# A change to a kernel

A Trainium2 kernel in raw Bass. Each change is traced through the code before it is run; then its result is given, and at the end why.

## The inputs

From the reference program:

~~~python
D_MODEL = 2048
BATCH = 1
SEQ = 256
DEPTH = 1
MIX_WIDTH = D_MODEL
HGRN_HEADS = 8
HGRN_KDIM = 128
HGRN_VDIM = MIX_WIDTH // 2 // HGRN_HEADS
HGRN_CHUNK = 64
ATTN_HEADS = 8
ATTN_HEAD_DIM = MIX_WIDTH // 2 // ATTN_HEADS
IDX_HEADS = 16
IDX_DIM = 64
DSA_TOPK = 256
DSA_QBLOCK = 64
N_MEM = 256
CROSS_HEADS = 4
CROSS_HEAD_DIM = 128
CROSS_WIDTH = CROSS_HEADS * CROSS_HEAD_DIM
D_FF = 4 * D_MODEL
EPS = 1e-6
HG_K = HGRN_HEADS * HGRN_KDIM
HG_V = HGRN_HEADS * HGRN_VDIM
ATT_W = ATTN_HEADS * ATTN_HEAD_DIM
SPLIT_SIZES = (HG_K, HG_K, HG_V, HG_V, ATT_W, ATT_W, ATT_W, IDX_HEADS * IDX_DIM, IDX_DIM, IDX_HEADS)
SPLIT_POINTS = tuple(int(p) for p in np.cumsum(SPLIT_SIZES)[:-1])
IN_WIDTH = int(sum(SPLIT_SIZES))
OUT_WIDTH = HG_V + ATT_W
DEPTH_2 = 2
MEM_LEN = 256
HEAD_DIM = 128
MIX_W = D_MODEL
MEM_HEADS = 4
MEM_W = MEM_HEADS * HEAD_DIM
POOL_W = MIX_W - MEM_W
POOL_WINDOWS = (2, 4, 8, 16)
POOL_GROUPS = len(POOL_WINDOWS)
POOL_GC = POOL_W // POOL_GROUPS
def setup_inputs(seed=0):
    out = dict(first_inputs(seed))
    for name, value in second_inputs(seed + 1).items():
        if name != "x":
            out[name + "_2"] = value
    return out
def setup_inputs(seed=0):
    import zlib
    import numpy as np
    out = dict(_drawn_inputs(seed))
    spreads = {}
    factors = {'hgrn_lb_logits': 8.0,
     'hgrn_onorm': 5.572,
     'attn_qnorm': 8.0,
     'attn_knorm': 8.0,
     'norm_cross': 8.0,
     'mem_norm': 8.0,
     'xq_norm': 8.0,
     'xk_norm': 8.0,
     'norm_mlp': 3.155,
     'norm_g_2': 2.871,
     'mem_norm_g_2': 8.0,
     'a_pool_scale_2': 4.517,
     'kv_norm_g_2': 8.0,
     'cmp_pe_2': 6.907}
    for name, (base, spread) in spreads.items():
        noise = np.random.default_rng([zlib.crc32(name.encode()), seed]).standard_normal(out[name].shape)
        drawn = base * np.exp(spread * noise) if base else spread * noise
        out[name] = __import__('jax').numpy.asarray(drawn.astype(out[name].dtype))
    for name, factor in factors.items():
        out[name] = (out[name] * factor).astype(out[name].dtype)
    return out
~~~

## The kernel

This version passes the check below. Parts that the changes do not touch are left out, as marked.

~~~python
from contextlib import ExitStack
import concourse.bass as bass
from concourse import mybir
F32 = mybir.dt.float32
I32 = mybir.dt.int32
F32R = mybir.dt.float32r
ALU = mybir.AluOpType
ACT = mybir.ActivationFunctionType
AX = mybir.AxisListType.X
P = 128
D = 2048
KT = D // P
T = 256
# ... lines 14 to 20 left out
UNITS = 4
# ... lines 22 to 39 left out
class Gemm:
    def __init__(self, b0, blocks, g0, groups, rows, width):
        self.b0, self.blocks, self.g0, self.groups, self.rows, self.width = b0, blocks, g0, groups, rows, width
        self.units = 8 * blocks // groups
    def made(self, n=0):
        return 8 * self.b0 + self.units * (n + 1)
    def unit(self, u):
        half = (self.rows + 1) // 2
        return (0, half) if u % 2 == 0 else (half, self.rows - half)
def plan_stream():
    order = [("hgrn_qf", 4, 4), ("hgrn_v", 2, 2), ("gate_q_k", 6, 6), ("idx_q", 2, 2), ("idx_tail", 1, 1, 4, 80),
             ("attn_v", 2, 2), ("cross_k", 1, 1), ("cross_v", 1, 1),
             ("mem_k0", 1, 1), ("mem_v0", 1, 1), ("mix_out", 4, 4),
             ("cross_q", 1, 1), ("mem_k1", 1, 1), ("mem_v1", 1, 1), ("cross_out", 1, 4),
# ... lines 54 to 61 stand in the diff
        plan[name] = Gemm(b, blocks, g, groups, *(shape or (4, 512)))
        b += blocks
        g += groups
    return plan
def build_program(nc, a):
    PLAN = plan_stream()
    ctx = ExitStack()
    with ctx:
# ... lines 70 to 80 left out
        w_high = sb("w_high", [P, UNITS, CHUNK // 2], F32R)
        w_low = sb("w_low", [P, UNITS, CHUNK // 2], F32R)
# ... lines 83 to 85 left out
        ones = sb("ones", [P, P])
# ... lines 87 to 104 left out
        bank = [ctx.enter_context(nc.psum_tensor(f"bank{i}", [P, 512], F32)) for i in range(8)]
        landed = [sem(f"landed{i}") for i in range(RING)]
        units_used = sem("units_used")
        high_ready = sem("high_ready")
        low_ready = sem("low_ready")
        evacuated = sem("evacuated")
# ... lines 111 to 129 left out
        norm_folded = sem("norm_folded")
        norm_sums = sem("norm_sums")
        norm_root = sem("norm_root")
        x_ready = sem("x_ready")
# ... lines 134 to 243 left out
        def blocks(c):
# ... lines 245 to 308 left out
        def units_of(*names):
            return [(name, k) for name in names for k in range(8 * PLAN[name].blocks)]
# ... lines 311 to 313 left out
        BESIDE_MEM0 = units_of("pool_in")[:16]
# ... lines 315 to 318 left out
        TURN_UNITS = 2
        TRAIL = 2
        LEAD_FROM = (0, 0, 0, 1, 2, 3, 4, 5, 6)
        EARLY_LEAD_FROM = tuple(range(9))
        FIRST_LEAD_FROM = (0, 1, 4, 5, 6, 7, 8, 9, 10)
        MLP_SUMS_AT = 9
# ... lines 325 to 331 stand in the diff
        ROPE_NEEDED = {NSA[0]: 6, NSA[1]: len(ROPE_TURNS)}
        HEADS_NORMED = {**{DSA[2 * n]: 5 + n for n in range(4)}, CROSS[0]: 10, CROSS[2]: 12}
        SILU_STEP = 46
# ... lines 335 to 339 left out
        BESIDE_INDEX = units_of("attn_v")
        BESIDE_MIX_HEADS = units_of("cross_k", "cross_v")
        BESIDE_DSA = units_of("mem_k0", "mem_v0")
        BESIDE_CROSS = units_of("mem_k1", "mem_v1")
        CROSS_HEADS = 12
        CROSS_Y = 8
        BESIDE_CHAINS = ("gate_q_k", "idx_q", "attn_v", "cross_k", "cross_v", "mem_k0", "mem_v0", "cross_q", "mem_k1",
                         "mem_v1", "pool_zm", "nsa_zq", "nsa_qm", "nsa_zm")
        TOKENS_FIRST = ("attn_v", "cross_v", "mem_v0", "mem_v1")
        NEW_ROWS = {"cross_k": 8, "mem_k0": 16, "mem_k1": 24}
        NEW_OPERAND = {"nsa_gate": "nsa"}
        BESIDE_NSA = units_of("nsa_zq", "nsa_qm", "nsa_zm")
        @block.sync
        def _(sp):
# ... lines 354 to 367 left out
            def stream(name, source):
                g = PLAN[name]
                def block_of(n, b, more):
# ... lines 371 to 377 stand in the diff
                        dst = ring[:, j, 0:g.rows * g.width].rearrange("p (k n) -> p k n", k=g.rows)
                        sp.dma_start(dst, source(n, j)).then_inc(landed[j], 16)
                        if g.b0 == 0 and isinstance(n, int) and n == 0 and j == 0:
                            sp.dma_start(tokens[:, :, FIRST_COLS:D], x_rows[:, :, FIRST_COLS:D]).then_inc(tokens_rest_in, 16)
                        if g.b0 == 0 and isinstance(n, int) and n == 0 and j == 1:
# ... lines 383 to 389 stand in the diff
                    with sp.Fori(0, g.blocks - peel) as i:
                        block_of(i + peel, g.b0 + peel, i * 8)
            def columns(w, col0):
# ... lines 393 to 395 left out
            stream("hgrn_qf", columns(w_in, 0))
            stream("hgrn_v", columns(w_in, 2048))
            stream("gate_q_k", columns(w_in, 3072))
            stream("idx_q", columns(w_in, 7168))
            w_in3 = w_in.rearrange("(k p) n -> p k n", p=P)
            stream("idx_tail", lambda n, j: w_in3[:, 4 * j:4 * j + 4, 8192:8272])
# ... lines 402 to 404 left out
            stream("attn_v", columns(w_in, 6144))
            load_memory()
            w_mem = a["w_mem_kv_2"].rearrange("l k n -> (l k) n")
            stream("cross_k", columns(a["wk_x"].rearrange("l k n -> (l k) n"), 0))
# ... lines 409 to 411 left out
            stream("cross_v", columns(a["wv_x"].rearrange("l k n -> (l k) n"), 0))
            stream("mem_k0", columns(w_mem[0:D, :], 0))
            stream("mem_v0", columns(w_mem[0:D, :], 512))
            stream("mix_out", columns(a["w_out"].rearrange("l k n -> (l k) n"), 0))
            stream("cross_q", columns(a["wq_x"].rearrange("l k n -> (l k) n"), 0))
            stream("mem_k1", columns(w_mem[D:2 * D, :], 0))
            stream("mem_v1", columns(w_mem[D:2 * D, :], 512))
            wo3 = a["wo_x"].rearrange("l (k p) n -> p (l k) n", p=P)
            stream("cross_out", lambda n, j: wo3[:, :, 512 * j:512 * j + 512])
            w_up = a["w_up"].rearrange("l k n -> (l k) n")
            w_down = a["w_down"].rearrange("l k n -> (l k) n")
            for part in range(4):
                stream(f"up{part}", columns(w_up, part * FF_PART))
                stream(f"down{part}", columns(w_down[part * FF_PART:(part + 1) * FF_PART, :], 0))
# ... lines 426 to 429 left out
            stream("pool_qm", columns(w_a, 3072))
            stream("pool_zm", columns(w_a, 3584))
            stream("pool_in", columns(w_a, 0))
            w_pool = a["a_w_pool_2"].rearrange("l g (k p) n -> p (l g) k n", p=P)
            stream("pool_mix", lambda n, j: w_pool[:, j, :, :])
            w_out2 = a["w_out_2"].rearrange("l k n -> (l k) n")
            out0_part = columns(w_out2[0:D, :], 0)
            stream("out0", lambda n, j: out0_part(n, GATED_FIRST[j]))
            w_kv = a["w_kv_2"]
            stream("cmp_kv", columns(w_kv, 0))
            stream("sel_k", columns(w_kv, 1024))
            stream("sel_v", columns(w_kv, 1536))
            stream("win_k", columns(w_kv, 2048))
# ... lines 443 to 452 stand in the diff
            stream("nsa_zm", columns(w_b, 3620))
            sp.wait_ge(h_turned, 8)
            sp.wait_ge(x_ready, x_made["nsa"] + 4)
            sp.dma_start(final_gain, spread(a["final_g_2"].rearrange("(o n) -> o n", o=1), 0, P)).then_inc(final_gain_in, 16)
            stream("out1", columns(w_out2[D:2 * D, :], 0))
# ... lines 458 to 464 left out
        def _(pool):
            count = [0]
            def then(ins):
                count[0] += 1
                ins.then_inc(pool_order, 1)
                pool.wait_ge(pool_order, count[0])
# ... lines 471 to 475 left out
            pool.memset(ones[:, :], 1.0)
# ... lines 477 to 499 left out
            def low_parts(name):
                g = PLAN[name]
                pieces = 4 if name in BESIDE_CHAINS else 2
                if name in HID:
                    pool.wait_ge(low_ready, 8 * g.b0)
                    pool.sem_inc(low_ready, 8)
                    return
                def block_of(b, more, more_blocks=False):
                    for u in range(8):
# ... lines 509 to 513 left out
                        pool.wait_ge(high_ready, 8 * b + u + 1 + more)
# ... lines 515 to 520 left out
                peel = g.blocks if g.blocks < 3 else int(g.b0 == 0)
# ... lines 522 to 529 left out
        def _(pe):
# ... lines 531 to 537 left out
            def accumulate(out, w, x, start, stop, tokens_first=False):
                (wh, wl), (xh, xl) = w, x
                for n, (a_, b_) in enumerate(((wh, xh), (wh, xl), (wl, xh))):
                    lhs, rhs = (b_, a_) if tokens_first else (a_, b_)
                    mm = pe.matmul(out, lhs, rhs, start=start and n == 0, stop=stop and n == 2,
                                   skip_group_check=True)
                return mm
            def features_unit(g, b, u, pair, x, first, of, more=0):
                pe.wait_ge(low_ready, 8 * b + u + 1 + more)
                wh, wl = parts(u, g)
                r0, rows = g.unit(u)
# ... lines 549 to 555 left out
                mm.then_inc(units_used, 1)
            def tokens_unit(g, b, u, pair, x, first, of, more=0):
                pe.wait_ge(low_ready, 8 * b + u + 1 + more)
                wh, wl = parts(u, g)
                r0, rows = g.unit(u)
# ... lines 561 to 567 left out
                mm.then_inc(units_used, 1)
            def narrow_unit(g, b, u, pair, x, first, of):
                pe.wait_ge(low_ready, 8 * b + u + 1)
                wh, wl = parts(u, g)
                r0, rows = g.unit(u)
                for k in range(rows):
                    kt = first + r0 + k
                    mm = accumulate(pair[0][0:g.width, 0:T], (wh[:, k, :], wl[:, k, :]), x(kt),
                                    start=(kt == 0), stop=(kt == of - 1))
# ... lines 577 to 583 stand in the diff
                    for u in range(8):
                        if sums and made is not None and 8 * n + u == sums_at:
                            sums()
                        if wait and u % 2 == 0:
                            pe.wait_ge(ready, made + u // 2 + 1)
                        unit(g, g.b0 + n, u, pair_of(g.g0 + n), x, 4 * (u // 2), KT, more)
                peel = g.blocks if g.blocks < 4 else (begun if made is None else 2)
                for n in range(begun, peel):
                    block_of(n, 0, 0, made is not None and n == 0)
                if peel < g.blocks:
                    with pe.Fori(0, (g.blocks - peel) // 2) as i:
                        for q in range(2):
                            block_of(peel + q, i * 16, i * 2, False)
# ... lines 597 to 620 left out
            pe.wait_ge(tokens_in, 16)
            for n in range(2):
                turn_row(n)
# ... lines 624 to 637 stand in the diff
                pe.wait_ge(head_squares, n + 1)
                if n >= BATCH:
                    pe.wait_ge(head_logs, n - BATCH + 1)
                pe.matmul(bank[4 + n % BATCH][:, :], ones[:, :], head_sq[:, n % 2, :], start=True, stop=True)\
                  .then_inc(head_sums, 1)
            def scores(n):
                it = items[n]
                if n >= 2 and items[n - 2].mask is None:
                    pe.wait_ge(exp_ready, n - 1)
                elif n >= 2:
# ... lines 648 to 668 left out
            def weigh_values(n):
# ... lines 670 to 676 left out
                if it.widths == CMP:
                    mm = pe.matmul(o, it.v[0:N_CMP, :], pT[0:N_CMP, P:3 * P], start=it.first, stop=it.last,
                                   skip_group_check=True)
                else:
                    pe.matmul(o, it.v[:, 0, :], pT[:, P:3 * P], start=it.first, stop=False, skip_group_check=True)
                    if it.widths == FULL:
                        pe.matmul(o[:, 0:P], it.v[:, 1, :], pT[:, 0:P], start=False, stop=False,
                                  skip_group_check=True)
                    mm = pe.matmul(o[:, P:T], it.v[:, 1, :], pT[:, 3 * P:4 * P], start=False, stop=it.last,
                                   skip_group_check=True)
                mm.then_inc(values_summed, 1)
            def one_unit(name, k):
                g, n, u = PLAN[name], k // 8, k % 8
                if u == 0:
                    group_free(g.g0 + n)
                if name in NEW_ROWS and n == 0:
                    pe.wait_ge(rows_kept, NEW_ROWS[name] + u + 1)
                if name in NEW_OPERAND and n == 0 and u % 2 == 0:
                    pe.wait_ge(x_ready, x_made[NEW_OPERAND[name]] + u // 2 + 1)
                unit = tokens_unit if name in TOKENS_FIRST else narrow_unit if name == "nsa_gate" else features_unit
                unit(g, g.b0 + n, u, pair_of(g.g0 + n), operand, 4 * (u // 2), KT)
# ... lines 698 to 705 left out
            def attend(which, units=(), trail=()):
                for n, beside in enumerate(side_by_side(units, len(which) + LAG + 1)):
# ... lines 708 to 715 left out
                    if which[0] + n == MEM1[0]:
                        pe.wait_ge(evacuated, PLAN["nsa_qm"].g0 + 1)
# ... lines 718 to 773 left out
            def hgrn_out(m):
                if m >= 2:
                    pe.wait_ge(hg_done, m - 1)
                for h in range(2):
# ... lines 778 to 780 left out
                    pe.matmul(o[:, 0:P], v[:, 0, :], hg_diag[:, 2 * n, :], start=(h == 0), stop=False,
                              skip_group_check=True)
                    pe.matmul(o[:, P:T], v[:, 1, :], hg_diag[:, 2 * n + 1, :], start=False, stop=False,
                              skip_group_check=True)
                    mm = pe.matmul(o[:, P:T], v[:, 0, :], hg_cross[:, n, :], start=False, stop=True,
                                   skip_group_check=True)
                mm.then_inc(hg_out, 1)
            def hgrn_sum(m):
# ... lines 789 to 791 left out
                pe.matmul(bank[5][:, :], ones[:, :], hg_osq, start=True, stop=True).then_inc(hg_sum, 1)
# ... lines 793 to 825 left out
            def heads(pairs, units):
                for first, steps in batches(pairs, units):
                    for k, beside in enumerate(steps):
                        for name, u in beside:
                            one_unit(name, u)
# ... lines 831 to 834 left out
            def turned_memory(units, scaled, begun=0):
                pe.wait_ge(rows_scaled, scaled)
                for n in range(KT // 2):
                    if n >= begun:
                        turn_row(n)
                    for name, u in units[LEAD_FROM[n]:LEAD_FROM[n + 1]]:
                        one_unit(name, u)
# ... lines 842 to 846 left out
            product("mix_out", features_unit, operand, made=x_made["mix_y"])
            g = PLAN["cross_q"]
            group_free(g.g0)
# ... lines 850 to 856 stand in the diff
                    turn_row(u - 5)
            turned_memory(BESIDE_CROSS, 2, 2)
            heads(CROSS_PAIRS, BESIDE_CROSS[LEAD:CROSS_HEADS])
            attend(CROSS, BESIDE_CROSS[CROSS_HEADS:-TRAIL], BESIDE_CROSS[-TRAIL:])
            g = PLAN["cross_out"]
            pe.wait_ge(x_ready, x_made["cross_y"] + 1)
            for u in range(8):
                if u % 2 == 0:
                    group_free(g.g0 + u // 2)
                features_unit(g, g.b0, u, pair_of(g.g0 + u // 2), lambda kt: operand(CROSS_Y + kt), 0, 4)
            def add_down_rows(j, pair):
                for f in range(4):
                    for h in range(TH):
                        col = (f % 2) * T + h * P
                        pe.matmul(pair[f // 2][:, col:col + P], down_rows[:, h, (4 * j + f) * P:(4 * j + f) * P + P],
                                  ident[:, :], start=False, stop=False, skip_group_check=True)
# ... lines 873 to 890 left out
            for part in range(4):
                g = PLAN[f"up{part}"]
                for n in range(4):
                    group_free(g.g0 + n)
                    for u in range(8):
                        if part == 0 and n == 0 and u % 2 == 0:
                            pe.wait_ge(x_ready, x_made["mlp"] + u // 2 + 1)
# ... lines 898 to 917 left out
            product("pool_qm", features_unit, operand, made=x_made["pool"], sums=norm_sum)
            product("pool_zm", features_unit, operand)
            pe.wait_ge(evacuated, PLAN["pool_zm"].g0)
            attend(MEM0, BESIDE_MEM0)
            product("pool_in", features_unit, operand, begun=2)
            g = PLAN["pool_mix"]
            for u in range(8):
                j = u // 2
                if u % 2 == 0:
                    group_free(g.g0 + j)
                    pe.wait_ge(x_ready, x_made["pooled"] + j + 1)
                features_unit(g, g.b0, u, pair_of(g.g0 + j),
                              lambda kt: (x_high[:, 3 * j + kt, :], x_low[:, 3 * j + kt, :]), 0, 3)
            product("out0", features_unit, lambda kt: operand(4 * GATED_FIRST[kt // 4] + kt % 4), made=x_made["pool_y"])
            product("cmp_kv", features_unit, operand, made=x_made["kv"], sums=lambda: norm_sum(columns=True))
# ... lines 933 to 941 left out
            pe.matmul(bank[5][0:ROT, 0:T], ones[0:1, 0:ROT], rstd[0:1, 0, 0:T], start=True, stop=True)
            pe.matmul(bank[6][0:ROT, 0:2], inv_row[0:1, :], ones[0:1, 0:2], start=True, stop=True)\
              .then_inc(rope_pos, 1)
            product("sel_k", features_unit, operand)
            product("sel_v", tokens_unit, operand)
# ... lines 947 to 950 left out
            product("win_k", features_unit, operand)
            product("win_v", tokens_unit, operand)
            pe.wait_ge(evacuated, PLAN["win_v"].g0)
# ... lines 954 to 959 stand in the diff
                hid = bank[2 * (g.g0 % 2)][0:4 * N_CMP, 0:g.width]
                for u in range(8):
                    if u % 2 == 0:
                        pe.wait_ge(landed[u // 2], 16 * (g.b0 + 1))
                    for k in range(4):
                        l = 4 * u + k
                        at = (l % 8) * g.width
                        mm = pe.matmul(hid, blocks(c)[:, l, :], ring[:, u // 2, at:at + g.width], start=(l == 0),
                                       stop=(l == CMP_LEN - 1))
                    mm.then_inc(units_used, 1)
# ... lines 970 to 978 left out
            def second_layer():
# ... lines 980 to 982 left out
                for kv in range(4):
                    for m in range(2):
                        mm = pe.matmul(bank[5][0:N_CMP, kv * P:kv * P + P],
                                       hidT[:, 1, m, kv * N_CMP:kv * N_CMP + N_CMP], cmp_w2[:, 1, m, :],
                                       start=(kv == 0 and m == 0), stop=(m == 1), skip_group_check=True)
# ... lines 988 to 991 left out
            def swap_queries(n):
                pe.wait_ge(evacuated, PLAN["nsa_q"].g0 + n // 2 + 1)
                swap_halves(proj[0:ROT, 24 + 2 * n:26 + 2 * n, :], 2 * T)
            def turn_gates():
                pe.wait_ge(evacuated, PLAN["nsa_gate"].g0 + 1)
# ... lines 997 to 1000 left out
            def turn_h(i):
                pe.wait_ge(evacuated, PLAN["out0"].g0 + 4)
# ... lines 1003 to 1007 left out
                                      ident[:, :])
                mm.then_inc(h_turned, 1)
# ... lines 1010 to 1016 stand in the diff
                if n in H_TURN_AFTER:
                    turn_h(H_TURN_AFTER.index(n))
            pe.wait_ge(h_kept, 8)
            attend(range(NSA[0], MEM1[-1] + 1), BESIDE_NSA[ROPED:-TRAIL], BESIDE_NSA[-TRAIL:])
            product("out1", tokens_unit, operand, made=x_made["nsa_y"])
        @block.scalar
        def _(act):
            count = [0]
            def then(ins):
                count[0] += 1
                ins.then_inc(act_order, 1)
                act.wait_ge(act_order, count[0])
            made = [0]
            gemm_of = {b: g for g in PLAN.values() for b in range(g.b0, g.b0 + g.blocks)}
            last_unit = 8 * len(gemm_of)
            def high_unit(g, b, u, more=0):
                r0, rows = g.unit(u)
                n = rows * g.width
                if u % 2 == 0:
# ... lines 1036 to 1041 stand in the diff
                   .then_inc(high_ready, 1)
            def high(count):
# ... lines 1044 to 1050 stand in the diff
                    high(8 - begun)
                    turns, first = g.blocks - 2, 12
                if root:
                    high(sums_at - 2 - TURN_UNITS)
                    root()
                    high(10 - sums_at)
                    turns, first = g.blocks - 2, 12
                if turns >= 2:
                    with act.Fori(0, turns) as i:
                        for u in range(first, first + 8):
                            high_unit(g, g.b0 + u // 8, u % 8, i * 8)
                    made[0] += 8 * turns
                else:
                    high(8 * max(turns, 0))
                if turns >= 0 and not but_last:
                    high(8)
# ... lines 1067 to 1072 left out
            def square(c, squares):
                act.activation(squares[:, c * 1024:c * 1024 + 1024], flat_h(4 * c), ACT.Square).then_inc(norm_squares, 1)
# ... lines 1075 to 1079 left out
            def norm_turn(name, slot, cols, squares=scratch, freed=0, begun=0):
                g = PLAN[name]
                high_parts(name, but_last=True, begun=begun)
                for u in range(8):
# ... lines 1084 to 1086 left out
                    elif u == 0:
# ... lines 1088 to 1096 left out
            def root(columns=False):
# ... lines 1098 to 1182 left out
            def attend(which, units=()):
                first, end = which[0], which[-1] + 1
                for k, beside in enumerate(side_by_side(units, len(which) + LAG + 1)):
# ... lines 1186 to 1191 left out
                    if n == SILU_STEP:
                        act.wait_ge(evacuated, PLAN["nsa_qm"].g0)
# ... lines 1194 to 1226 left out
            high(20 - made[0] + 8 * PLAN["hgrn_v"].b0)
# ... lines 1228 to 1231 left out
            high_parts("idx_tail")
# ... lines 1233 to 1246 left out
            for n, beside in enumerate(side_by_side(BESIDE_INDEX, HGRN_OUT_STEPS + IDX_STEPS)):
# ... lines 1248 to 1260 left out
            rows_high_parts(G_MEM)
            heads(MIX_PAIRS, BESIDE_MIX_HEADS[LEAD:], MIX_PAIRS[0], MIX_PAIRS[BATCH])
            rows_high_parts(G_M2A, late=MIX_PAIRS[BATCH:])
# ... lines 1264 to 1272 stand in the diff
            attend(CROSS, BESIDE_CROSS[CROSS_HEADS:-TRAIL])
            high(TRAIL)
            g = PLAN["cross_out"].g0
            high_parts("cross_out", but_last=True)
# ... lines 1277 to 1285 left out
            high(TURN_UNITS)
# ... lines 1287 to 1289 left out
            for part in range(4):
                high_parts(f"up{part}", None if part else lambda: root(columns=True), sums_at=MLP_SUMS_AT)
                if part < 3:
                    high_parts(f"down{part}")
            norm_turn("down3", 0, G_2A)
            high_parts("pool_qm", root)
            high_parts("pool_zm")
# ... lines 1297 to 1306 left out
            def high_pooled(n):
                act.wait_ge(units_used, 8 * (PLAN["pool_in"].b0 + 5) + (3 * n + 2) // 2 + 1)
# ... lines 1309 to 1312 left out
            for n, units in enumerate((1, 2, 1, 2)):
                high_pooled(n)
                high(units)
            act.wait_ge(units_used, PLAN["pool_in"].made(5))
# ... lines 1317 to 1323 left out
            norm_turn("out0", 1, G_KV, freed=2, begun=4)
            high_parts("cmp_kv", lambda: root(columns=True))
# ... lines 1326 to 1330 left out
            high_parts("win_k")
            for u in range(8):
                if u < UNITS:
                    high(1)
# ... lines 1335 to 1351 stand in the diff
                           ACT.Copy).then_inc(hid_act, 1)
            high(1)
            act.wait_ge(gates_turned, 1)
# ... lines 1355 to 1357 left out
            for i, n in enumerate(H_TURN_AFTER):
# ... lines 1359 to 1364 left out
            high(ROPED)
            attend(range(NSA[0], MEM1[-1] + 1), BESIDE_NSA[ROPED:-TRAIL])
            def high_y(c):
                act.wait_ge(y_gated, c + 1)
                act.wait_ge(units_used, 8 * PLAN["nsa_zm"].b0 + 2 * c + 2)
# ... lines 1370 to 1406 left out
        def _(dve):
            count = [0]
            def then(ins):
                count[0] += 1
                ins.then_inc(dve_order, 1)
                dve.wait_ge(dve_order, count[0])
            def read_out(g, q, i, put):
                n = g.g0 + q
                dve.wait_ge(units_used, i * (2 * g.units) + g.made(q))
# ... lines 1416 to 1456 left out
            def residual_group(name, j):
                g = PLAN[name]
                dve.wait_ge(units_used, g.made(j))
                for c in range(2):
                    h = hT[:, 4 * j + 2 * c:4 * j + 2 * c + 2, :].rearrange("p a t -> p (a t)")
                    last = dve.tensor_tensor(h, bank[2 * ((g.g0 + j) % 2) + c][:, :], h, ALU.add)
                last.then_inc(evacuated, 1)
            def residual(name):
                g = PLAN[name]
                dve.wait_ge(evacuated, g.g0)
                with dve.Fori(0, 2) as i:
                    for q in range(2):
                        n = g.g0 + q
                        dve.wait_ge(units_used, i * (2 * g.units) + g.made(q))
                        for c in range(2):
                            h = hT[:, bass.ds(i * 8 + (4 * q + 2 * c), 2), :].rearrange("p a t -> p (a t)")
                            last = dve.tensor_tensor(h, bank[2 * (n % 2) + c][:, :], h, ALU.add)
# ... lines 1474 to 1479 left out
            def split_tile_group(t, c, n):
                split(pair_tile(t, n), flat(x_high, n * c, n), flat(x_low, n * c, n)).then_inc(x_ready, 1)
# ... lines 1482 to 1491 left out
            def fold_three(squares):
                dve.wait_ge(norm_squares, 4 * normed[0] + 3)
                for c in (1, 2):
                    then(dve.tensor_tensor(squares[:, 0:1024], squares[:, 0:1024],
# ... lines 1496 to 1503 stand in the diff
                fold_last(squares)
            def residual_and_operand(name, slot, cols, squares=scratch, begun=0):
                g = PLAN[name]
                dve.wait_ge(evacuated, g.g0)
                for j in range(begun, 3):
                    residual_group(name, j)
                for p in range(6):
                    last = h_low_parts(slot, cols, 2 * p, 2)
                    if p % 2:
                        last.then_inc(x_ready, 1)
                residual_group(name, 3)
                fold_three(squares)
                h_low_parts(slot, cols, 12, 4).then_inc(x_ready, 1)
                fold_last(squares)
# ... lines 1518 to 1526 left out
            def square_rows(n):
                dve.wait_ge(tokens_in, 16 * (n + 2))
                for h in range(TH):
                    last = dve.tensor_tensor_reduce(pair_tile(48 + 8 * h, 8), tokens[:, h, :], tokens[:, h, :], 1.0, 0.0,
                                                    ALU.mult, ALU.add, tok_rstd[:, h:h + 1])
                last.then_inc(rows_squared, 1)
            turned = [0]
            def operand_rows(name, cols, keep_h=False, after={}):
                for n in range(KT // 2):
# ... lines 1536 to 1546 left out
                    if n % 2:
                        dve.wait_ge(rows_kept, turned[0])
                        dve.sem_inc(x_ready, 1)
# ... lines 1550 to 1633 left out
            def first_low(u):
                dve.wait_ge(high_ready, u + 1)
# ... lines 1636 to 1693 left out
            for step in range(HG_STEPS):
# ... lines 1695 to 1709 left out
                else:
# ... lines 1711 to 1717 left out
                    dve.tensor_tensor(dec[:, :, 0, :], dec[:, :, 0, :], total(1), ALU.add).then_inc(hg_exp, 1)
# ... lines 1719 to 1742 left out
            dve.wait_ge(units_used, g.made())
# ... lines 1744 to 1806 left out
            for c in range(4):
                if c == 2:
                    read_out_ended(BESIDE_DSA[-TRAIL:], places)
                dve.wait_ge(units_used, 8 * PLAN["mem_v0"].b0 + 2 * c + 2)
# ... lines 1811 to 1817 left out
            dve.wait_ge(units_used, 8 * PLAN["mem_v1"].b0 + CROSS_Y // 2 + 2)
            split(pair_tile(28, 4), flat(x_high, CROSS_Y, 4), flat(x_low, CROSS_Y, 4)).then_inc(x_ready, 1)
# ... lines 1820 to 1824 left out
            h_low_parts(0, G_MLP, 0, 4).then_inc(x_ready, 1)
            residual_group("cross_out", 2)
            h_low_parts(0, G_MLP, 4, 4).then_inc(x_ready, 1)
            residual_group("cross_out", 3)
            h_low_parts(0, G_MLP, 8, 4).then_inc(x_ready, 1)
            fold_three(scratch)
            h_low_parts(0, G_MLP, 12, 4).then_inc(x_ready, 1)
            fold_last(scratch)
            scale_known()
            dve.sem_inc(hidden_ready, 1)
            for part in range(4):
                g = PLAN[f"up{part}"]
                for q in range(4):
                    n = 4 * part + q
                    dve.wait_ge(hidden_ready, n + 1)
                    dve.wait_ge(units_used, g.made(q))
# ... lines 1841 to 1907 left out
            dve.sem_inc(windows_done, 1)
            def low_split(t, x, n):
                splits[0] += 1
                dve.wait_ge(split_high, splits[0])
                dve.tensor_tensor(flat(x_low, x, n), pair_tile(t, n), flat(x_high, x, n), ALU.subtract).then_inc(x_ready, 1)
# ... lines 1913 to 1917 left out
            for j in range(4):
                g = PLAN["pool_mix"].g0 + j
                dve.wait_ge(silu_ready, 2 + (3 * j + 2) // 4)
                dve.wait_ge(units_used, PLAN["pool_mix"].made(j))
# ... lines 1922 to 1932 left out
            def rotate(n):
# ... lines 1934 to 1949 left out
                dve.tensor_tensor(x, a_, b_, ALU.add).then_inc(rope_done, 1)
            def rope_angles():
# ... lines 1952 to 1956 left out
                then(dve.tensor_scalar(turns, ang, 0.15915494309189535, 12582912.0, ALU.mult, ALU.add))
                then(dve.tensor_scalar(turns, turns, 12582912.0, None, ALU.subtract))
                for part in TWO_PI_PARTS:
                    then(dve.scalar_tensor_tensor(out=ang, in0=turns, scalar=-part, in1=ang, op0=ALU.mult, op1=ALU.add))
# ... lines 1961 to 1963 left out
            def build_blocks(c):
                dve.wait_ge(evacuated, PLAN["cmp_kv"].g0 + c + 1)
                for kv in range(4):
                    z = proj[:, 4 * c + kv, :].rearrange("p (m r) -> p r m", r=CMP_STRIDE)
                    for half in range(2):
                        l = slice(CMP_STRIDE * half, CMP_STRIDE * half + CMP_STRIDE)
                        last = dve.tensor_tensor(blocks(c)[:, l, kv * N_CMP:kv * N_CMP + N_CMP],
                                                 z[:, :, half:half + N_CMP],
                                                 spread(pe_cols[:, c, l].rearrange("p (l n) -> p l n", n=1), 2, N_CMP),
                                                 ALU.add)
                last.then_inc(blocks_built, 1)
            def hidden_read(c):
                dve.wait_ge(hid_act, c + 1)
                dve.sem_inc(evacuated, 1)
# ... lines 1978 to 1991 left out
            for p in range(8):
                last = h_low_parts(0, G_2B, 2 * p, 2)
                if p % 2:
                    last.then_inc(x_ready, 1)
# ... lines 1996 to 2007 stand in the diff
                              ALU.mult).then_inc(cmp_ready, 1)
            dve.wait_ge(cmp_ready, 1)
            g, queries = PLAN["nsa_q"], scaled_tiles(24)
# ... lines 2011 to 2018 left out
            places = {"nsa_zq": scaled_tiles(36), "nsa_qm": scaled_tiles(48), "nsa_zm": scaled_tiles(52)}
# ... lines 2020 to 2023 left out
            def low_y(c):
                dve.wait_ge(y_high, c + 1)
                dve.tensor_tensor(flat(x_low, 4 * c, 4), pair_tile(NSA_Y[c][0], 4), flat(x_high, 4 * c, 4), ALU.subtract)\
                   .then_inc(x_ready, 1)
# ... lines 2028 to 2030 left out
            attend(range(NSA[0], MEM1[-1] + 1), BESIDE_NSA[ROPED:-TRAIL], places,
# ... lines 2032 to 2035 left out
            read_out_ended(BESIDE_NSA[-TRAIL:], places)
# ... lines 2037 to 2041 left out
            for j in range(4):
                g, cols = PLAN["out1"], slice(512 * j, 512 * j + 512)
                if j < 3:
                    read_out(g, j, 0,
                             lambda n, c, b: dve.tensor_tensor(tokens[:, c, cols], b[:, :], tokens[:, c, cols], ALU.add))
                    dve.wait_ge(evacuated, g.g0 + j + 1)
                else:
                    dve.wait_ge(units_used, g.made(j))
# ... lines 2050 to 2061 left out
            dve.tensor_reduce(final_mean, final_sums, AX, ALU.add).then_inc(final_summed, 1)
# ... lines 2063 to 2089 left out
~~~

## The check

Each version is built for the chip and then run in the instruction-level simulator with its race detector on. The run must end, and the outputs must be finite and agree with the reference within bounds. A version can fail by a data race, a semaphore race, a deadlock, NaN or inf, wrong values, a read of memory that it has not written, or a refusal by the build. The simulator fills memory that was never written with NaN and refuses most reads of bytes that still belong to an earlier tile.

## Change 1, to the kernel above

~~~diff
--- before.py
+++ after.py
@@ -54,8 +54,7 @@
              *((f"{side}{part}", 4, 4) for part in range(4) for side in ("up", "down")),
              ("pool_qm", 1, 1), ("pool_zm", 1, 1), ("pool_in", 6, 6), ("pool_mix", 1, 4, 3, 384), ("out0", 4, 4),
              ("cmp_kv", 2, 2), ("sel_k", 1, 1), ("sel_v", 1, 1), ("win_k", 1, 1), ("win_v", 1, 1),
-             ("cmp_hid_k", 1, 1, 8, 256), ("cmp_hid_v", 1, 1, 8, 256),
-             ("nsa_gate", 1, 1, 4, 36), ("nsa_q", 3, 3), ("nsa_zq", 3, 3), ("nsa_qm", 1, 1), ("nsa_zm", 1, 1),
+             ("cmp_hid_k", 1, 1, 8, 256), ("nsa_gate", 1, 1, 4, 36), ("cmp_hid_v", 1, 1, 8, 256), ("nsa_q", 3, 3), ("nsa_zq", 3, 3), ("nsa_qm", 1, 1), ("nsa_zm", 1, 1),
              ("out1", 4, 4)]
     plan, b, g = {}, 0, 0
     for name, blocks, groups, *shape in order:
@@ -325,7 +324,7 @@
         TURN_AT = 2
         ROPED = 2
         HID = ("cmp_hid_k", "cmp_hid_v")
-        FROM_RING = ("cmp_hid_v", "nsa_gate")
+        FROM_RING = ("nsa_gate", "nsa_q")
         NSA_Y = ((24, 36), (28, 40), (32, 44), (48, 52))
         H_TURN_AFTER = (11, 13, 14, 16, 18, 20, 21, 22)
         IDX_SQUARE_STEP, IDX_ROOT_STEP = 10, 14
@@ -371,7 +370,7 @@
                     for j in range(4):
                         need = 8 * b + 2 * j - 2 * RING + 2
                         if need > 0:
-                            if name in FROM_RING:
+                            if name in FROM_RING and b == g.b0:
                                 sp.wait_ge(units_used, need)
                             else:
                                 sp.wait_ge(low_ready, need + more)
@@ -383,7 +382,7 @@
                             load_other_gains()
                         if name == "cross_v" and j == 1:
                             load_second_memory()
-                peel = g.blocks if g.blocks < 3 or name == "out0" else int(g.b0 == 0)
+                peel = g.blocks if g.blocks < 3 or name in ("out0", "nsa_q") else int(g.b0 == 0)
                 for n in range(peel):
                     block_of(n, g.b0 + n, 0)
                 if peel < g.blocks:
@@ -443,10 +442,10 @@
             stream("win_v", columns(w_kv, 2560))
             w1 = a["cmp_w1_2"].rearrange("i (l p) n -> p i l n", p=P)
             stream("cmp_hid_k", lambda n, j: w1[:, 0, 8 * j:8 * j + 8, :])
-            stream("cmp_hid_v", lambda n, j: w1[:, 1, 8 * j:8 * j + 8, :])
             w_b = a["b_w_in_2"].rearrange("l k n -> (l k) n")
             w_b3 = w_b.rearrange("(k p) n -> p k n", p=P)
             stream("nsa_gate", lambda n, j: w_b3[:, 4 * j:4 * j + 4, 1536:1572])
+            stream("cmp_hid_v", lambda n, j: w1[:, 1, 8 * j:8 * j + 8, :])
             stream("nsa_q", columns(w_b, 0))
             stream("nsa_zq", columns(w_b, 1572))
             stream("nsa_qm", columns(w_b, 3108))
@@ -577,7 +576,7 @@
                 mm.then_inc(units_used, 1)
             def pair_of(g):
                 return bank[2 * (g % 2)], bank[2 * (g % 2) + 1]
-            def product(name, unit, x, made=None, ready=x_ready, sums=None, begun=0, sums_at=6):
+            def product(name, unit, x, made=None, ready=x_ready, sums=None, begun=0, sums_at=7):
                 g = PLAN[name]
                 def block_of(n, more, more_groups, wait):
                     group_free(g.g0 + n, more_groups)
@@ -624,14 +623,10 @@
             normed = [0]
             def norm_sum(squares=scratch, columns=False):
                 pe.wait_ge(norm_folded, normed[0] + 1)
-                for k in range(4):
-                    mm = pe.matmul(bank[4][:, 0:T], ones[:, :], squares[:, k * T:k * T + T], start=(k == 0),
-                                   stop=(k == 3), skip_group_check=True)
+                mm = pe.matmul(bank[4][:, 0:T], ones[:, :], squares[:, 0:T], start=True, stop=True, skip_group_check=True)
                 for h in range(TH if columns else 0):
-                    for k in range(4):
-                        t = k * T + h * P
-                        mm = pe.matmul(bank[4][:, T + 2 * h:T + 2 * h + 2], squares[:, t:t + P], ones[:, 0:2],
-                                       start=False, stop=(k == 3), skip_group_check=True)
+                    mm = pe.matmul(bank[4][:, T + 2 * h:T + 2 * h + 2], squares[:, h * P:h * P + P], ones[:, 0:2],
+                                   start=False, stop=True, skip_group_check=True)
                 mm.then_inc(norm_sums, 1)
                 normed[0] += 1
             def head_sum(n):
@@ -850,7 +845,7 @@
             for u in range(8):
                 if u % 2 == 0:
                     pe.wait_ge(x_ready, x_made["cross"] + u // 2 + 1)
-                if u == 6:
+                if u == 7:
                     norm_sum(pair_tile(16, 16))
                 features_unit(g, g.b0, u, pair_of(g.g0), operand, 4 * (u // 2), KT)
                 if u in (5, 6):
@@ -954,6 +949,9 @@
             for t in (16, 18):
                 swap_halves(proj[0:ROT, t:t + 2, :], 2 * T)
             for c, name in enumerate(HID):
+                if c:
+                    for unit in units_of("nsa_gate"):
+                        one_unit(*unit)
                 g = PLAN[name]
                 group_free(g.g0)
                 pe.wait_ge(blocks_built, c + 1)
@@ -1010,7 +1008,7 @@
             beside = {9: turn_hidden, 10: turn_gates, 12: second_layer, 15: swap_compressed}
             for n, after in enumerate((17, 19, 25, 27, 32, 33)):
                 beside[after] = lambda n=n: swap_queries(n)
-            for n, (name, k) in enumerate(units_of("nsa_gate", "nsa_q") + BESIDE_NSA[:ROPED]):
+            for n, (name, k) in enumerate(units_of("nsa_q") + BESIDE_NSA[:ROPED], 8):
                 one_unit(name, k)
                 if n in beside:
                     beside[n]()
@@ -1036,6 +1034,8 @@
                     act.wait_ge(landed[u // 2], 16 * (b + 1) + 2 * more)
                 if g is PLAN["nsa_gate"] and u < UNITS:
                     act.wait_ge(units_used, PLAN["win_v"].made())
+                elif g is PLAN["nsa_q"] and b == g.b0 and u < UNITS:
+                    act.wait_ge(units_used, 8 * PLAN["nsa_gate"].b0 + UNITS + u + 1)
                 elif 8 * b + u >= UNITS:
                     act.wait_ge(units_used, 8 * b + u + 1 - UNITS + more)
                 act.activation(w_high[:, u % UNITS, 0:n], ring[:, u // 2, r0 * g.width:r0 * g.width + n], ACT.Copy)\
@@ -1044,7 +1044,7 @@
                 for k in range(made[0], min(made[0] + count, last_unit)):
                     high_unit(gemm_of[k // 8], k // 8, k % 8)
                 made[0] += count
-            def high_parts(name, root=None, but_last=False, sums_at=6, begun=0):
+            def high_parts(name, root=None, but_last=False, sums_at=7, begun=0):
                 g = PLAN[name]
                 turns, first = g.blocks - 1, 4
                 if begun:
@@ -1264,9 +1264,9 @@
             attend(DSA, BESIDE_DSA[LEAD:-TRAIL])
             high(TRAIL)
             norm_turn("mix_out", 0, G_CROSS, pair_tile(16, 16))
-            high(4 - TURN_UNITS)
+            high(5 - TURN_UNITS)
             root()
-            high(2)
+            high(1)
             rows_high_parts(G_M2B, EARLY_LEAD_FROM)
             act.wait_ge(evacuated, PLAN["mem_k1"].g0)
             heads(CROSS_PAIRS, BESIDE_CROSS[LEAD:CROSS_HEADS])
@@ -1335,17 +1335,18 @@
                 else:
                     act.wait_ge(units_used, 8 * PLAN["win_v"].b0 + u + 1)
                 h_high_parts(0, G_2B, 2 * u, 2)
-            act.wait_ge(high_ready, made[0])
-            act.sem_inc(high_ready, 16)
-            made[0] += 16
             for c, name in enumerate(HID):
-                if c:
-                    high(UNITS)
+                act.wait_ge(high_ready, made[0])
+                act.sem_inc(high_ready, 8)
+                made[0] += 8
+                high(UNITS)
                 g = PLAN[name].g0
                 act.wait_ge(units_used, PLAN[name].made())
                 act.activation(hid_rows[:, c, :], bank[2 * (g % 2)][0:4 * N_CMP, 0:PLAN[name].width], ACT.Silu)\
                    .then_inc(hid_act, 1)
-            high(9)
+                if c == 0:
+                    high(UNITS)
+            high(1)
             act.wait_ge(hid_turned, 1)
             act.activation(hidT.rearrange("p c m n -> p (c m) n"),
                            bank[6][:, 0:256].rearrange("p (a n) -> p a n", a=4)[:, :, 0:4 * N_CMP],
@@ -1496,8 +1497,9 @@
                                            squares[:, 1024 * c:1024 * c + 1024], ALU.add))
             def fold_last(squares):
                 dve.wait_ge(norm_squares, 4 * normed[0] + 4)
-                dve.tensor_tensor(squares[:, 0:1024], squares[:, 0:1024], squares[:, 3072:4096], ALU.add)\
-                   .then_inc(norm_folded, 1)
+                then(dve.tensor_tensor(squares[:, 0:1024], squares[:, 0:1024], squares[:, 3072:4096], ALU.add))
+                then(dve.tensor_tensor(squares[:, 0:512], squares[:, 0:512], squares[:, 512:1024], ALU.add))
+                dve.tensor_tensor(squares[:, 0:T], squares[:, 0:T], squares[:, T:2 * T], ALU.add).then_inc(norm_folded, 1)
                 normed[0] += 1
             def fold(squares=scratch):
                 fold_three(squares)
@@ -1996,12 +1998,14 @@
             keep("win_v", scaled_rows(win_v))
             for n in (2, 3):
                 rotate(n)
+            g = PLAN["nsa_gate"]
+            dve.wait_ge(units_used, 8 * g.b0 + 4)
             hidden_read(0)
-            hidden_read(1)
-            g = PLAN["nsa_gate"]
             dve.wait_ge(units_used, g.made())
             dve.tensor_tensor(gate_rows, bank[2 * (g.g0 % 2)][0:36, 0:T], scale_rows_[0:36, :], ALU.mult)\
                .then_inc(evacuated, 1)
+            dve.wait_ge(evacuated, g.g0 + 1)
+            hidden_read(1)
             dve.wait_ge(cmp_second, 1)
             dve.tensor_copy(vcmp[0:N_CMP, :, :].rearrange("p m d -> p (m d)"), bank[5][0:N_CMP, :])
             dve.tensor_scalar(kcmpT[:, 0:4 * N_CMP], bank[7][:, 0:4 * N_CMP], -ATT_SCALE, None,
~~~

### Trace

1. Hunks in order.
 - Plan: `nsa_gate` moves between `cmp_hid_k` and `cmp_hid_v`.
 - `FROM_RING` becomes gate and `nsa_q`; the `units_used` branch is limited to `b == g.b0`; `nsa_q` is fully peeled on SP; stream order follows.
 - `sums_at` default goes 6→7 in `product` and `high_parts`; `norm_sum` issues one matmul per region of bank 4; cross_q sums at u=7.
 - PE runs the gate's units between the two HID products; the later loop enumerates from 8.
 - ACT: new wait for `nsa_q`; 3/1 split around the cross `root()`; HID loop rearranged over `high_ready`.
 - DVE: two more folds; `hidden_read` and gate reads reordered over `evacuated`.

2. Plan numbers, by summing. win_v is block 79, group 85. cmp_hid_k is block 80, group 86; nsa_gate 81, 87; cmp_hid_v 82, 88; nsa_q blocks 83-85, groups 89-91. `pair_of`: hid_k banks 0,1; gate 2,3; hid_v 0,1; nsa_q's first 2,3. From nsa_q on, numbers are as before.

3. Does each ring refill wait for its last reader? Slots go by j of 4, and `need = 8 * b + 2 * j - 2 * RING + 2`; with four slots this is 8(b-1)+2j+2.
 - Gate (81): units_used ≥ 642+2j, so PE has finished hid_k's units 2j and 2j+1, which read the ring directly.
 - hid_v (82): low_ready ≥ 650+2j, the gate's low parts; Pool reaches them after the high parts.
 - nsa_q (83): units_used ≥ 658+2j, hid_v's units.
 - Blocks 84 and 85: low_ready ≥ 666+2j and 674+2j. Full peeling makes `b` the true block, so the FROM_RING branch is taken once only.
 Each wait names the correct reader.

4. Can `low_ready` reach a value early through Pool's jump? For hid_v, `pool.wait_ge(low_ready, 8 * g.b0)` is ≥ 656, then +8 gives 664. It cannot precede the gate's lows. The call order of `low_parts` is left out.

5. ACT counts. `made[0]` = 640: wait 640, add 8 → 648. `high(UNITS)` does block 81 units 0-3; Silu of hid_k; `high(UNITS)` units 4-7 → 656. Second trip: wait 656, add 8 → 664; `high(UNITS)` does nsa_q 0-3; Silu of hid_v; `high(1)` unit 4 → 669. The old code: 640+16+4+9 = 669. The later constants still fit.

6. w_high slots, `u % UNITS`. Gate 0-3 wait for win_v.made() = 640. Gate 4-7 wait 649 to 652, that is gate units 0-3. nsa_q 0-3 wait 8*81+4+u+1 = 653+u: gate unit 4+u, the slot's real predecessor, since hid_v takes no slot. nsa_q unit 4 waits 665, nsa_q unit 0. w_low follows, since Pool waits for `high_ready`, which comes after those waits.

7. Can the chain stop? DVE first waits units_used ≥ 652 (four gate units), then `hid_act` ≥ 1. Gate 0-3 highs are issued before the Silu, and their ring data needs only hid_k's units. PE's gate needs its operand, whose low parts DVE makes earlier, and its bank pair free, which is win_v's evacuation. No gate unit needs hid_k's `evacuated`. Then Silu posts, DVE adds evacuated 87, and PE's hid_v may use banks 0,1. Gate's made is 656; DVE reads bank 2 and adds 88; nsa_q's first group needs 88. No cycle appears.

8. Could a sequencer-side `sem_inc(evacuated, 1)` overtake an engine's increment? `hidden_read(0)` comes after units_used 652, and PE's gate had already passed its wait for win_v's evacuation. `hidden_read(1)` is preceded by `dve.wait_ge(evacuated, g.g0 + 1)`, 88, which includes the gate's own completion. So `turn_gates`, waiting 88, cannot be released by the hidden read. That added wait closes the suspicion.

9. PSUM: Silu reads bank 0 while PE writes bank 2; different banks. hid_v's first matmul to bank 0 follows evacuated 87, which follows `hid_act` 1. nsa_q in banks 2,3 follows the gate's read. The Trainium skill's PSUM page requires such ordering per bank, and it holds.

10. The later PE loop: `enumerate(..., 8)` gives n=9 for nsa_q unit 1, as before. `turn_hidden` there needs the second Silu, which needs hid_v done and nsa_q highs 0-3, whose slots come from finished gate units. `second_layer` at 12 follows unit 4, whose high part precedes ACT's `hid_turned` wait. This advances.

11. Fold arithmetic. Width 1024 → 512 → 256, each `then` waiting for completion before the next op, as the Trainium skill's VectorE page requires for a same-engine read after write. The last fold increments `norm_folded` on completion. PE reads columns 0:T; columns h*P to h*P+P lie within 256. The old sum over k of k*T+t equals the folded value. In bank 4 the first matmul starts and clears the bank's bits; the column matmuls write other columns with start=False and overwrite where the bits are clear. Sums agree.

12. Does unit 7 starve PE before `norm_sum`? The `first = 12` with 8-TURN_UNITS = 6 highs in the root branch gives entry at 6. Now high(3) reaches 9, root, high(3) reaches 12. Units 0-6 are thus ready before PE sums at 7; high unit 8 needs five units used, available. For cross_q: 2→3 before root and 2→1 after, total unchanged. pool_qm has one block, and 7 is still inside it. The MLP passes its own 9.

13. cross_q: `turn_row(1)` now precedes `norm_sum`. `turn_row(0)` already did. The body of `turn_row`, with its bank, is left out.

14. gate_rows is now written before hid_v's matmuls end. Its allocation and that of `blocks(c)` are left out, so overlap cannot be judged; the printed lines show none. Operand legality: narrow_unit writes 36 partitions of bank 2 and DVE reads `[0:36, 0:T]` of `bank[2 * (87 % 2)]`, the same bank.

15. Weighing: no printed line yields a fault. The riskiest new access is the reuse of w_high slots by nsa_q across hid_v, closed by `8 * PLAN["nsa_gate"].b0 + UNITS + u + 1`; next the hidden read's increment, closed by the wait for 88. The forecast is a pass, with the hidden allocations as the remaining doubt.

Verdict before the run: it passes the check (chance of passing: 80 in 100).

### Result

The version passed the check. It also gave the right result on a Trainium2 chip.

## Why change 1 passed

A near version failed with a semaphore race:

~~~text
SemaphoreRace: DVE (I-21554) increments semaphore 107:evacuated from 88 to 89 and is not ordered after PE (I-14342)'s wait for it >= 88, which can be met by DVE (I-21552) (incremented it to 88) and also by this update: on hardware the wait may pass after either.
~~~

From that version to this one:

~~~diff
--- before.py
+++ after.py
@@ -2005,4 +2005,5 @@
             dve.tensor_tensor(gate_rows, bank[2 * (g.g0 % 2)][0:36, 0:T], scale_rows_[0:36, :], ALU.mult)\
                .then_inc(evacuated, 1)
+            dve.wait_ge(evacuated, g.g0 + 1)
             hidden_read(1)
             dve.wait_ge(cmp_second, 1)
~~~

The easiest place to break is the `evacuated` count where DVE reads the gate out between the two hidden products. The gate is group 87, so its `tensor_tensor` into `gate_rows` brings `evacuated` to 88 on completion. `hidden_read(1)` follows on the same queue. It waits for `hid_act` 2, which needs only the second Silu and not the gate's read, and then does `dve.sem_inc(evacuated, 1)`.

Without a wait between them, nothing holds that increment behind the in-flight `tensor_tensor`. The near version's message says so: a PE wait for >= 88 can be met by I-21552 and also by I-21554, the update to 89. I-21552 is likely the gate's `.then_inc(evacuated, 1)` and I-21554 the `sem_inc`. The PE wait is likely the group wait before `nsa_q`, whose first group, 89, reuses the gate's banks 2 and 3.

The added `dve.wait_ge(evacuated, g.g0 + 1)` is a wait for 88, so the count cannot move on until the gate's own increment has arrived. The rule comes from the message. The PSUM page of the Trainium skill agrees: an update on an engine instruction fires at its completion, while a sequencer instruction waits only for earlier dispatch. `hidden_read(0)` is held in another way, behind the PE wait itself, by `dve.wait_ge(units_used, 8 * g.b0 + 4)`, 652, which the gate's units reach only after PE passed its wait for win_v's evacuation.

The trace in hindsight. The forecast was right. Step 8 decided it: it asked whether the sequencer's increment could overtake the engine's and closed it with the wait for 88, the very line the near version lacked. It named `turn_gates` as the wait protected; step 7 had noted that the first group of `nsa_q` also needs 88, and the message does not say which PE wait it was.

Recounted and holding: blocks 79 to 85, `made[0]` 640 to 669, slot waits 649 to 652 and 653+u, refills 642+2j to 674+2j. Steps 4, 13 and 14 rested partly on left-out lines (the order of `low_parts` calls, the body of `turn_row`, the allocations). The simulator and chip passes show no fault there.

To carry over. When a reordering puts a sequencer `sem_inc` right after an engine instruction that increments the same semaphore, check that the sequencer first waits for the engine's own increment (or makes an explicit drain), or that the `sem_inc` is held behind the waiter's own wait, since otherwise a waiter on the lower value could be released by either.
